# A change to a kernel

A Trainium2 kernel in raw Bass. Each change is traced through the code before it is run; then its result is given, and at the end why.

## The inputs

From the reference program:

~~~python
D_MODEL = 1024
BATCH = 1
SEQ = 256
DEPTH = 2
CHUNK = 64
D_MIX = D_MODEL
D_LRU = D_MIX // 2
LRU_BLOCKS = 8
LRU_BLOCK = D_LRU // LRU_BLOCKS
CONV_WIDTH = 4
LRU_C = 8.0
D_ATTN = D_MIX - D_LRU
HEAD_DIM = 64
N_Q_HEADS = D_ATTN // HEAD_DIM
N_KV_HEADS = 2
Q_PER_KV = N_Q_HEADS // N_KV_HEADS
D_KV = N_KV_HEADS * HEAD_DIM
WINDOW = 128
WINDOW_CHUNKS = WINDOW // CHUNK
BAND = WINDOW_CHUNKS * CHUNK
ROT_DIM = HEAD_DIM // 4
ROPE_THETA = 500000.0
MASK_VALUE = -1e30
OFF_GATE = D_LRU
OFF_Q = 2 * D_LRU
OFF_K = OFF_Q + D_ATTN
OFF_V = OFF_K + D_KV
D_IN = OFF_V + D_KV
D_FF = 2816
N_EXPERTS = 8
TOP_K = 2
D_FF_EXPERT = 2816
MOE_BLOCK = 256
N_DENSE = (DEPTH + 1) // 2
N_MOE = DEPTH // 2
DEEPNORM_ALPHA = (2 * DEPTH) ** 0.25
DEEPNORM_BETA = (8 * DEPTH) ** -0.25
LN_EPS = 1e-5
kernel_name = 'hybrid_rglru_swa_moe_deepnorm'
F32 = jnp.float32
~~~

The reference program's inputs, by name, type and shape:

~~~text
x: float32 [1, 256, 1024]
ln1_g: float32 [2, 1024]
ln1_b: float32 [2, 1024]
w_in: float32 [2, 1024, 1792]
conv_w: float32 [2, 4, 512]
conv_b: float32 [2, 512]
lru_wa: float32 [2, 8, 64, 64]
lru_ba: float32 [2, 512]
lru_wx: float32 [2, 8, 64, 64]
lru_bx: float32 [2, 512]
lru_lambda: float32 [2, 512]
attn_sink: float32 [2, 8]
w_out: float32 [2, 1024, 1024]
ln2_g: float32 [2, 1024]
ln2_b: float32 [2, 1024]
ffn_w_gate: float32 [1, 1024, 2816]
ffn_w_up: float32 [1, 1024, 2816]
ffn_w_down: float32 [1, 2816, 1024]
router_w: float32 [1, 1024, 8]
router_b: float32 [1, 8]
exp_w_gate: float32 [1, 8, 1024, 2816]
exp_w_up: float32 [1, 8, 1024, 2816]
exp_w_down: float32 [1, 8, 2816, 1024]
~~~

## The kernel

This version passes the check below. Parts that the changes do not touch are left out, as marked.

~~~python
from contextlib import ExitStack
import numpy as np
import concourse.bass as bass
from concourse import mybir
F32 = mybir.dt.float32
F32R = mybir.dt.float32r
I32 = mybir.dt.int32
U32 = mybir.dt.uint32
ALU = mybir.AluOpType
ACT = mybir.ActivationFunctionType
AX = mybir.AxisListType.X
P = 128
T = 256
NT = T // P
D = 1024
KT = D // P
DEPTH = 2
# ... lines 18 to 20 left out
HD = 64
# ... lines 22 to 28 left out
NE = 8
ALPHA = float((2 * DEPTH) ** 0.25)
# ... lines 31 to 36 left out
SLOTS = RAW + 2
# ... lines 38 to 41 left out
FFP = 3 * NCH
# ... lines 43 to 58 left out
GATHER_AFTER = {17: 0, 20: 1}
# ... lines 60 to 72 left out
FIRST_GATHER_AFTER = {25: 0, 28: 1}
# ... lines 74 to 77 left out
def home(J, i):
    if isinstance(J, int):
        r, at = divmod(J * FFP + i, SLOTS)
# ... lines 81 to 89 left out
WARM = {"start": 8, "x1": 5, "mixer": 0, "dense": 0, "last_mixer": 0, "tile": 4, "tile2": 2, "split": 3, "rank": 7,
# ... lines 91 to 94 left out
class Steps:
    def __init__(self, eng, sem):
        self.eng, self.sem, self.base, self.k = eng, sem, 0, 0
    def link(self, ins):
        self.mark(ins)
        self.settle()
    def mark(self, ins):
        self.k += 1
        ins.then_inc(self.sem, 1)
    def settle(self):
        self.eng.wait_ge(self.sem, self.base + self.k)
def build(nc, W, x_d, par_d, wbd_d, gb_d, cst_d, rt_d, out_d):
    with ExitStack() as ctx:
        def sb(name, shape, dt=F32):
            return ctx.enter_context(nc.sbuf_tensor(name, shape, dt))
        def sem(name):
            return ctx.enter_context(nc.semaphore(name))
        raw, low = [], []
        for s in range(RAW):
            with nc.sbuf_tensor(f"raw{s}", [P, PW], F32) as raw_piece:
                raw.append(raw_piece)
            low.append(sb(f"low{s}", [P, PW], F32R))
        whi = sb("whi", [P, SPLIT, PW], F32R)
        x = sb("x", [P, NT, D])
        with nc.sbuf_tensor("ah", [P, KT * T], F32R) as ah:
            pass
        xgh = sb("xgh", [P, KT, P], F32R)
        xg = sb("xg", [P, KT, NARROW])
        hT = sb("hT", [P, 2, 2 * P])
        al = sb("al", [P, KT * T], F32R)
        hth = sb("hth", [P, NT, FC], F32R)
        htl = sb("htl", [P, NT, FC], F32R)
        ident = sb("ident", [P, P])
        par = sb("par", [P, DEPTH, PARW])
        cs = sb("cs", [P, NT, 2, ROT])
        nsp = sb("nsp", [P, 5, DEPTH, CT])
        sm = sb("sm", [P, 5, 16])
        bnst = sb("bnst", [P, NT, 2, 6])
        mv = sb("mv", [P, NT, 2])
        rstd = sb("rstd", [P, NT])
        eps = sb("eps", [P, 1])
        extra_i = sb("extra_i", [P, 1], I32)
        jobs_i = sb("jobs_i", [P, NTAB], I32)
        junk = sb("junk", [P, 11])
        with nc.sbuf_tensor("scr", [P, 10384], F32) as scr:
            pass
        rtab = sb("rtab", [P, 3 * P + KT * NE + NE])
        msc = sb("msc", [P, 272])
        S = sb("S", [P, NT, P])
        ST = sb("ST", [P, NT, P], F32R)
        he = sb("he", [P, FC])
        yh = sb("yh", [P, D], F32R)
        yl = sb("yl", [P, D], F32R)
        with nc.sbuf_tensor("xT", [P, KT, T], F32) as xT:
            pass
        low_xT = sb("low_xT", [P, PW], F32R)
        tabs = sb("tabs", [P, 688])
        acc = sb("acc", [P, NT, D])
        with nc.sbuf_tensor("spare", [P, PW], F32) as spare:
# ... lines 154 to 159 stand in the diff
        xgl = al[:, 0:KT * P].rearrange("p (k s) -> p k s", k=KT)
        def region(first, n, pat=None, **kw):
            r = scr[:, first:first + n]
            return r.rearrange(pat, **kw) if pat else r
        wbd = region(0, 1024, pat="p (g c n) -> p g c n", g=2, c=CT)
# ... lines 165 to 174 left out
        gb = region(6160, 2048, pat="p (a n) -> p a n", a=2)
# ... lines 176 to 178 left out
        kT = region(9232, 640, pat="p (g t) -> p g t", g=NKV)
        vo = region(9872, 256, pat="p (t n) -> p t n", t=NT)
        ve = region(10128, 256, pat="p (t n) -> p t n", t=NT)
        hs = region(0, NT * FC, pat="p (t n) -> p t n", t=NT)
        tri = rtab[:, 0:P]
        ones = rtab[:, P:2 * P]
        iota = rtab[:, 2 * P:3 * P]
        rw = rtab[:, 3 * P:3 * P + KT * NE]
        rb = rtab[:, 3 * P + KT * NE:]
        def small(first, n, pat=None, **kw):
            r = msc[:, first:first + n]
            return r.rearrange(pat, **kw) if pat else r
        lg = small(0, 16, "p (t e) -> p t e", t=NT)
        mx8 = small(16, 16, "p (t e) -> p t e", t=NT)
        ix8 = small(32, 16, "p (t e) -> p t e", t=NT)
        ixf = small(48, 16, "p (t e) -> p t e", t=NT)
        oh = small(64, 32, "p (a t e) -> p a t e", a=2, t=NT)
        mk = small(96, 16, "p (t e) -> p t e", t=NT)
        tw = small(112, 8, "p (a t) -> p a t", a=4)
        wt_e = small(120, 16, "p (t e) -> p t e", t=NT)
        ps_e = small(136, 16, "p (t e) -> p t e", t=NT)
        wt = small(152, 2 * (NTAB + 1), "p (t e) -> p t e", t=NT)
        ps_ = small(188, 2 * NTAB, "p (t e) -> p t e", t=NT)
# ... lines 202 to 207 stand in the diff
        def tab(first, n=NE):
            return tabs[:, first:first + n]
        def grid(first):
            return tabs[:, first:first + NTAB * NE].rearrange("p (j e) -> p j e", j=NTAB)
        key, rank, small_e, job, cap = (tab(NE * i) for i in range(5))
# ... lines 213 to 221 left out
        bank = ctx.enter_context(nc.psum_tensor("bank", [P, 8, 512], F32))
        def piece_slot(s):
            if s < RAW:
                return raw[s][:, :]
            return spare[:, :] if s == RAW else xT[:, :, :].rearrange("p k t -> p (k t)")
# ... lines 227 to 243 left out
        gb_in = sem("gb_in")
        rt_in = sem("rt_in")
        warm_rdy = sem("warm_rdy")
        x_rdy = sem("x_rdy")
        xT_ps = sem("xT_ps")
# ... lines 249 to 271 left out
        y0_ps = sem("y0_ps")
        seed_rdy = sem("seed_rdy")
        res_rdy = sem("res_rdy")
        hT0_ps = sem("hT_ps_last_chunk_tile0")
        hTh0_rdy = sem("hTh_rdy_last_chunk_tile0")
# ... lines 277 to 284 stand in the diff
        pt_ps = sem("pt_ps")
        pt_sb = sem("pt_sb")
        pt2_sb = sem("pt2_sb")
        o_ps = sem("o_ps")
        seeded = sem("seeded")
# ... lines 290 to 295 left out
        std_rdy = sem("std_rdy")
# ... lines 297 to 302 left out
        lg_ps = sem("lg_ps")
        tw_in = sem("tw_in")
# ... lines 305 to 335 left out
        def xbank(t, g):
            return 6 * t + g
        @block.sync
        def _(sp):
# ... lines 340 to 351 left out
            for m in range(NJ * FFP):
# ... lines 353 to 355 left out
                elif m == RAW:
                    sp.wait_ge(o_ps, 2 * DEPTH)
                elif RAW < m < SLOTS:
                    sp.wait_ge(lg_ps, NT)
# ... lines 360 to 388 left out
            for n in range(2):
                sp.wait_ge(x_rdy, 2 * (2 * DEPTH - 1) * NT + n + 1)
# ... lines 391 to 394 left out
        def _(pool):
# ... lines 396 to 398 left out
            def low(p):
                for h in range(2):
                    pool.wait_ge(hi_rdy, 2 * p + h + 1)
                    nc.gpsimd.tensor_tensor(low_of(p)[:, h * HW:(h + 1) * HW], piece_slot(place(p)[0])[:, h * HW:(h + 1) * HW],
                                            whi[:, p % SPLIT, h * HW:(h + 1) * HW].bitcast(F32),
                                            ALU.subtract).then_inc(pool_lo, 1)
            def job_tables():
# ... lines 406 to 439 left out
                link(G.tensor_tensor(more2, cnt, cap, ALU.subtract))
# ... lines 441 to 443 left out
                link(G.tensor_tensor(pairs, by_e(ids), by_f(ids), ALU.subtract))
# ... lines 445 to 451 left out
                for at, on in ((at1, more1), (at2, more2)):
                    link(G.tensor_scalar(on, on, -99.0, 99.0, ALU.mult, ALU.add))
                    link(G.tensor_tensor(at, at, on, ALU.add))
                for g, at in ((in1, at1), (in2, at2)):
                    link(G.tensor_tensor(g, cols(iota[:, 0:NTAB]), rows(at), ALU.subtract))
# ... lines 457 to 467 left out
                link(G.tensor_tensor(off, part, off, ALU.subtract))
                def by_token(dst, values):
                    link(G.tensor_tensor(prod2, in0.unsqueeze(1).broadcast_to([P, NT, NTAB, NE]),
                                         values.unsqueeze(2).broadcast_to([P, NT, NTAB, NE]), ALU.mult))
                    link(G.tensor_tensor(prod2[:, :, :, 0:4], prod2[:, :, :, 0:4], prod2[:, :, :, 4:8], ALU.add))
                    link(G.tensor_tensor(prod2[:, :, :, 0:2], prod2[:, :, :, 0:2], prod2[:, :, :, 2:4], ALU.add))
                    return G.tensor_tensor(dst.unsqueeze(3), prod2[:, :, :, 0:1], prod2[:, :, :, 1:2], ALU.add)
                link(by_token(ps_, ps_e))
                G.tensor_tensor(ps_, ps_, off.unsqueeze(1).broadcast_to([P, NT, NTAB]), ALU.add).then_inc(tab_rdy, 1)
# ... lines 477 to 480 left out
            for l in range(DEPTH):
                if l:
                    pool.wait_ge(x_rdy, 4 * l * NT)
                pool.dma_start(scr[:, 0:1024], wbd_d[l]).then_inc(wbd_in, 16)
                if l == DEPTH - 1:
                    pool.wait_ge(ylru_rdy, 2 * DEPTH)
                    pool.dma_start(rtab[:], rt_d).then_inc(rt_in, 16)
                pool.wait_ge(pt_ps, 4 * (l + 1))
                pool.dma_start(gb.rearrange("p a n -> p (a n)"), gb_d[2 * l]).then_inc(gb_in, 16)
                if l == 0:
                    low(POOL_PIECES[0])
                pool.wait_ge(x_rdy, 2 * NT * (2 * l + 1))
                if l == 0:
# ... lines 494 to 499 stand in the diff
                    pool.wait_ge(gb_in, 16 * 4)
                    for n in range(2):
                        pool.wait_ge(xs_rdy, n + 1)
                        sl = acc[:, 0, n * 512:(n + 1) * 512]
                        nc.gpsimd.tensor_tensor(sl, sl, gbx[:, 1, n * 512:(n + 1) * 512], ALU.add).then_inc(xb_rdy, 1)
        @block.tensor
        def _(pe):
# ... lines 507 to 511 left out
            def transpose_x(ph, t, groups=(0, 1)):
                for g in groups:
                    if ph == 0:
                        pe.wait_ge(x_in[t], 16)
                        pe.wait_ge(ident_in, 16)
                    else:
                        pe.wait_ge(x_rdy, 2 * (NT * (ph - 1) + t) + g + 1)
                    for k in range(4):
                        last = nc.tensor.transpose(bank[:, xbank(t, g), k * P:(k + 1) * P],
                                                   x[:, t, (4 * g + k) * P:(4 * g + k + 1) * P], ident[:])
                    last.then_inc(xT_ps, 1)
            quiet = htl[:, :, :].rearrange("p t n -> p (t n)")
            def keep_warm(n, b, src=ah[:, 4 * T:4 * T + 512]):
                for _ in range(n):
                    nc.tensor.matmul(bank[:, b, :], src[:, 0:P], src, start=True, stop=True)
            def split_ready(ph, t, g):
                pe.wait_ge(xTl_rdy, 4 * ph + 2 * t + g + 1)
# ... lines 529 to 532 left out
            def mixer(l):
                p0 = l * (MIXP + FFP)
                def wslot(p):
                    s = p % SPLIT
                    return (whi[:, s, :].rearrange("p (k n) -> p k n", k=KT),
                            low_of(p).rearrange("p (k n) -> p k n", k=KT))
                def channels(p, b):
                    piece(p)
                    wh, wl = wslot(p)
                    for c in range(2):
                        for k in range(KT):
                            last = three(bank[:, b, c * T:(c + 1) * T], wh[:, k, c * P:(c + 1) * P],
                                         wl[:, k, c * P:(c + 1) * P], xTh[:, k, :], xTl[:, k, :], k == 0, k == KT - 1)
# ... lines 546 to 847 left out
            def between(i, J, wide, wide_before, wide_after, first, weight):
# ... lines 849 to 874 left out
                halves = FIRST_GATHER_AFTER if first else GATHER_AFTER
# ... lines 876 to 915 left out
            def narrow_job(J, n, wide_before, wide_after, weight):
# ... lines 917 to 921 left out
                def turn_h(c):
                    pe.wait_ge(h_rdy, J * NCH + (NT * NCH + c + 1))
                    for n in range(2):
                        last = nc.tensor.matmul(bank[n * NARROW:(n + 1) * NARROW, 6, 0:P],
                                                he[:, n * NARROW:(n + 1) * NARROW], ident[:], start=True, stop=True)
                    last.then_inc(hT_ps, 1)
                for i, (kind, c) in enumerate(FFORDER):
# ... lines 929 to 939 left out
                            last.then_inc(freed, 1)
                        if i == T_MID and h == 0:
                            turn_h(NCH - 1)
                    if i in T_AFTER:
# ... lines 944 to 967 stand in the diff
                nc.tensor.matmul(bank[:, 3, 0:NE], tri, mk[:, 0, :], start=True, stop=True)
                nc.tensor.matmul(bank[:, 3, NE:2 * NE], ones, mk[:, 0, :], start=True, stop=False)
                nc.tensor.matmul(bank[:, 3, NE:2 * NE], tri, mk[:, 1, :], start=False, stop=True).then_inc(pos_ps, 1)
                keep_warm(WARM["slots"], 4)
                nc.tensor.matmul(bank[:, 2, 0:NE], ones, mk[:, 0, :], start=True, stop=False)
                nc.tensor.matmul(bank[:, 2, 0:NE], ones, mk[:, 1, :], start=False, stop=True).then_inc(cnt_ps, 1)
            mixer(0)
            dense()
# ... lines 976 to 981 stand in the diff
                if J == NJ - 2:
                    extra = pe.value_load(extra_i[0:1, 0:1], min_val=0, max_val=EXTRA)
                if CLASSES[J] == "W":
                    wide_job(J, J // 2, J == 0)
# ... lines 986 to 988 left out
            def spread(jobs):
                pe.wait_ge(st_sb, jobs)
                pe.wait_ge(y_tail, 1)
                for t in range(NT):
                    for n in range(2):
                        pe.wait_ge(seeded1 if t else seeded, n + 1)
                        r = slice(n * NARROW, (n + 1) * NARROW)
# ... lines 996 to 1005 left out
        def _(act):
            act.dma_start(ident[:], cst_d[:, 0:P]).then_inc(ident_in, 16)
            def hi_half(p, h):
# ... lines 1009 to 1014 left out
                nc.scalar.activation(whi[:, p % SPLIT, h * HW:(h + 1) * HW], piece_slot(place(p)[0])[:, h * HW:(h + 1) * HW],
                                     ACT.Copy).then_inc(hi_rdy, 1)
# ... lines 1017 to 1019 left out
            def split_x(ph, t, groups=(0, 1)):
                for g in groups:
                    act.wait_ge(xT_ps, 4 * ph + 2 * t + g + 1)
                    nc.scalar.activation(xTh[:, 4 * g:4 * g + 4, t * P:(t + 1) * P],
                                         bank[:, xbank(t, g), :].rearrange("p (k t) -> p k t", k=4),
                                         ACT.Copy).then_inc(xTh_rdy, 1)
            def std(ph, then_hi):
                for t in range(NT):
                    act.wait_ge(var_rdy, NT * ph + t + 1)
                    if ph == 0:
                        act.wait_ge(eps_rdy, 1)
                    nc.scalar.activation(rstd[:, t:t + 1], mv[:, t, 1:2], ACT.Sqrt, bias=eps[:, 0:1]).then_inc(std_rdy, 1)
                    if t == 0 and then_hi:
                        hi_half(then_hi, 1)
# ... lines 1034 to 1044 stand in the diff
                    split_x(0, 0, (0,))
                    hi_half(0, 0)
                    split_x(0, 0, (1,))
                    hi_half(0, 1)
                    split_x(0, 1)
                    hi(1)
                    act.wait_ge(nsp_rdy, 1)
                    nc.scalar.activation(nsp[:, 2], nsp[:, 1], ACT.Exp, scale=-1.0).then_inc(nsp_e, 1)
                hi(p0 + 2)
                def rows_out(j, b, o):
                    act.wait_ge(used, 2 * (p0 + j + 1))
                    nc.scalar.activation(qkv[:, :, o * 256:(o + 1) * 256],
                                         bank[:, b, :].rearrange("p (t n) -> p t n", t=NT),
                                         ACT.Copy).then_inc(qkv_sb, 1)
                    hi(p0 + j + 3)
                def sigmoids(cp):
                    for g in range(2):
                        b = cp if g == 0 else 7 - cp
                        act.wait_ge(gate_ps, 4 * l + 2 * cp + g + 1)
                        for c in range(2):
                            o = TAPS * CT + (1 + g) * CT + 2 * cp + c
                            last = nc.scalar.activation(ri[:, g, 2 * cp + c, :], bank[:, b, c * T:(c + 1) * T],
# ... lines 1067 to 1070 left out
                for t in range(NT):
                    nc.scalar.activation(qkv[:, t, 0:512], bank[:, 2 + t, :], ACT.Copy).then_inc(qkv_sb, 1)
                hi(p0 + 4)
                for j in range(2):
                    act.wait_ge(used, 2 * (p0 + j + 3))
                    nc.scalar.activation(up[:, 2 * j:2 * j + 2, TAPS:TAPS + T],
                                         bank[:, j, :].rearrange("p (c t) -> p c t", c=2), ACT.Copy).then_inc(u_sb, 1)
# ... lines 1078 to 1083 left out
                for g in range(2):
                    for c in (2 * g, 2 * g + 1):
                        nc.scalar.activation(avec[:, c, :], ri[:, 0, c, :], ACT.Exp, scale=nsp[:, 0, l, c:c + 1])
                    for c in (2 * g, 2 * g + 1):
                        last = nc.scalar.activation(tmp[:, c, :], ri[:, 0, c, :], ACT.Tanh,
                                                    scale=nsp[:, 1, l, c:c + 1])
                    last.then_inc(at_rdy, 1)
                nc.scalar.activation(junk[:, 7 + l:8 + l], ident[:, 0:1], ACT.Sqrt)
# ... lines 1092 to 1101 left out
                nc.scalar.activation(kT[:, :, CH:CH + T], bank[:, 2, :].rearrange("p (g t) -> p g t", g=NKV),
                                     ACT.Copy).then_inc(qT_sb, 1)
                for b in range(2):
                    nc.scalar.activation(qT[:, 2 * b:2 * b + 2, :], bank[:, 3 + b, :].rearrange("p (r t) -> p r t", r=2),
                                         ACT.Copy).then_inc(qT_sb, 1)
# ... lines 1107 to 1111 left out
                nc.scalar.activation(ve[CH:P, 1, :], qkv[CH:P, 0, 640:768], ACT.Copy).then_inc(v_sb, 1)
                act.wait_ge(ylru_rdy, 2 * l + 2)
                nc.scalar.activation(xTh[:, 2:4, :], tmp[:, 2:4, :], ACT.Copy).then_inc(yh_rdy, 1)
# ... lines 1115 to 1125 left out
                for b in range(2):
                    act.wait_ge(pt_ps, 4 * l + b + 1)
                    nc.scalar.activation(pt[:, b], bank[:, SB[b], :].rearrange("p (r q) -> p r q", r=4),
                                         ACT.Copy).then_inc(pt_sb, 1)
                hi(p0 + 9)
                for g in range(2):
                    act.wait_ge(o_ps, 2 * l + g + 1)
                    nc.scalar.activation(xTh[:, 4 + 2 * g:6 + 2 * g, :],
                                         bank[:, g, :].rearrange("p (r t) -> p r t", r=2), ACT.Copy).then_inc(yh_rdy, 1)
# ... lines 1135 to 1139 left out
            def dense():
                def high_h(c):
                    act.wait_ge(hT_ps, c + 1)
                    nc.scalar.activation(hbuf[c % 2][0], bank[:, 6:8, 0:FC], ACT.Copy).then_inc(hTh_rdy, 1)
                def high_last(t):
# ... lines 1145 to 1148 left out
                    nc.scalar.activation(hbuf[(NCH - 1) % 2][0][:, t, :], bank[:, 6 + t, 0:FC],
                                         ACT.Copy).then_inc(hTh_rdy if t else hTh0_rdy, 1)
                nc.scalar.activation(junk[:, 4:5], ident[:, 0:1], ACT.Silu)
                for i in range(FFP):
# ... lines 1153 to 1167 left out
                    if i < NT:
                        act.wait_ge(x_rdy, 2 * (i + 1))
                        for n in range(2):
                            nc.scalar.activation(bank[:, 2 + 2 * i + n, :], x[:, i, n * 512:(n + 1) * 512], ACT.Copy,
                                                 scale=ALPHA).then_inc(seed_rdy, 1)
# ... lines 1173 to 1179 left out
                    if i == T_MID:
                        nc.scalar.activation(junk[:, 1:2], ident[:, 0:1], ACT.Sqrt)
                std(1, MIXP + FFP + 1)
            mixer(0)
            dense()
            mixer(1)
# ... lines 1186 to 1191 stand in the diff
                for b in range(2):
                    act.wait_ge(xg_ps, 2 * J + b + 1)
                    nc.scalar.activation(xgh[:, 4 * b:4 * b + 4], bank[:, 4 + b, :].rearrange("p (k s) -> p k s", k=4),
                                         ACT.Copy).then_inc(xgh_rdy, 1)
            def rows_out(J):
                act.wait_ge(tab_rdy, 3)
                act.wait_ge(xg_ps, 2 * J + 1)
                nc.scalar.activation(xr, bank[:, 4, :], ACT.Copy).then_inc(xr_sb, 1)
            def rows_narrow(J):
                act.wait_ge(xg_ps, 2 * J + 2)
                nc.scalar.activation(xg[:].rearrange("p (n j) s -> p n j s", n=2),
                                     bank[:, 5, :].rearrange("p (j n s) -> p n j s", j=4, n=2),
                                     ACT.Copy).then_inc(xg_sb, 1)
            def expert_split(J, n, i, h):
# ... lines 1206 to 1209 left out
                nc.scalar.activation(whi[:, q % SPLIT, h * HW:(h + 1) * HW], piece_slot(home(J, i)[0])[:, h * HW:(h + 1) * HW],
                                     ACT.Copy).then_inc(hi_rdy, 1)
            def copy_ST(J, weighted=False):
                act.wait_ge(st_ps, J + 1)
                if weighted:
                    nc.scalar.activation(ws, bank[:, 7, NT * P:NT * P + 1], ACT.Copy).then_inc(ws_sb, 1)
                nc.scalar.activation(ST[:], bank[:, 7, 0:2 * P].rearrange("p (t n) -> p t n", t=NT),
                                     ACT.Copy).then_inc(st_sb, 1)
            def y_high(J, wide_before):
                if wide_before:
                    nc.scalar.activation(yh[:], bank[:, 2:4, :].rearrange("p b n -> p (b n)"), ACT.Copy).then_inc(yh_sb, 1)
                else:
                    nc.scalar.activation(yh[:, 0:512], bank[:, 2, :], ACT.Copy).then_inc(yh_sb, 1)
            def wide_job(J, n, first):
                def high_h(c):
                    act.wait_ge(hT_ps, NCH + J * NCH + c + 1)
                    nc.scalar.activation(hth[:, c % 2, :], bank[:, 6, 0:FC], ACT.Copy).then_inc(hTh_rdy, 1)
# ... lines 1227 to 1251 left out
            def narrow_job(J, n, wide_before, next_wide):
# ... lines 1253 to 1255 left out
                def turned(c):
                    act.wait_ge(hT_ps, J * NCH + (NCH + c + 1))
                    nc.scalar.activation(hT[:, c % 2, 0:P], bank[:, 6, 0:P], ACT.Copy).then_inc(hT_sb, 1)
# ... lines 1259 to 1283 left out
            nc.scalar.activation(junk[:, 5:6], ident[:, 0:1], ACT.Silu)
# ... lines 1285 to 1294 left out
            for n in range(2):
                nc.scalar.activation(bank[:, LB[n], :], acc[:, 0, n * 512:(n + 1) * 512], ACT.Copy).then_inc(seeded, 1)
            act.wait_ge(freed, extra * FFP + NJ // 2 * FFP)
            act.wait_ge(ws_sb, extra + 1)
            nc.scalar.activation(y32, bank[:, 2, :], ACT.Copy, scale=ws).then_inc(y_tail, 1)
            nc.scalar.activation(junk[:, 3:4], ident[:, 0:1], ACT.Sqrt)
            for t in range(NT):
                act.wait_ge(var_last, t + 1)
                nc.scalar.activation(rstd[:, t:t + 1], mv[:, t, 1:2], ACT.Sqrt, bias=eps[:, 0:1]).then_inc(std_rdy, 1)
            act.wait_ge(rs_rdy, 1)
            for n in range(2):
                act.wait_ge(xc_rdy, n + 1)
                nc.scalar.activation(acc[:, 0, n * 512:(n + 1) * 512], bank[:, LB[n], :], ACT.Copy,
                                     scale=rstd[:, 0:1]).then_inc(xs_rdy, 1)
# ... lines 1309 to 1312 left out
        def _(dve):
            chain = Steps(dve, dve_step)
            link = chain.link
            V = nc.vector
            def lo_half(p, h):
# ... lines 1318 to 1321 left out
                V.tensor_tensor(low_of(p)[:, h * HW:(h + 1) * HW], piece_slot(place(p)[0])[:, h * HW:(h + 1) * HW],
                                whi[:, p % SPLIT, h * HW:(h + 1) * HW].bitcast(F32),
                                ALU.subtract).then_inc(lo_rdy, 3 if after_pool else 1)
# ... lines 1325 to 1327 left out
            def split_x(ph, t, groups=(0, 1)):
                for g in groups:
                    dve.wait_ge(xTh_rdy, 4 * ph + 2 * t + g + 1)
                    V.tensor_tensor(xTl[:, 4 * g:4 * g + 4, t * P:(t + 1) * P],
# ... lines 1332 to 1341 stand in the diff
                for y, at in halves(t):
                    V.scalar_tensor_tensor(y, x[:, t, at], ALPHA, y, ALU.mult, ALU.add).then_inc(res_rdy, 1)
            def norm(ph, last_piece):
                def sums(t):
                    if t == 0:
                        dve.wait_ge(y0_ps, ph + 1)
                    else:
                        dve.wait_ge(used, 2 * last_piece)
                    for n, (y, at) in enumerate(halves(t)):
                        chain.mark(V.bn_stats(bnst[:, t, n, :], y))
                def stats(t):
                    chain.settle()
                    V.bn_aggr(mv[:, t, :], bnst[:, t].rearrange("p a b -> p (a b)")).then_inc(var_rdy, 1)
# ... lines 1355 to 1360 stand in the diff
                    link(V.reciprocal(rstd[:, t:t + 1], rstd[:, t:t + 1]))
                    for y, at in halves(t):
                        V.scalar_tensor_tensor(x[:, t, at], y, rstd[:, t:t + 1], gb[:, 1, at],
                                               ALU.mult, ALU.add).then_inc(x_rdy, 1)
                sums(0)
                stats(0)
                scale(0)
                if ph == 0:
                    lo_half(last_piece, 1)
                if ph < 2:
                    split_x(ph + 1, 0)
                sums(1)
                stats(1)
# ... lines 1374 to 1381 stand in the diff
                link(V.tensor_scalar(nsp[:, 0], lam, -1.0, None, ALU.mult))
                V.tensor_tensor(nsp[:, 1], nsp[:, 0], lam, ALU.max).then_inc(nsp_rdy, 1)
            def softplus_series():
                dve.wait_ge(nsp_e, 1)
                y, s, s2, q = nsp[:, 2], nsp[:, 3], nsp[:, 4], nsp[:, 1]
                link(V.tensor_scalar(s2, y, 2.0, None, ALU.add))
                link(V.reciprocal(s2, s2))
# ... lines 1389 to 1398 left out
            def mixer(l):
# ... lines 1400 to 1407 left out
                chain.k += 3
                dve.wait_ge(dve_step, chain.base + chain.k)
# ... lines 1410 to 1421 left out
                chain.mark(V.tensor_scalar(sm[:, 4, :], sink, -1.0, None, ALU.mult))
                lo(p0 + 3)
                lo(p0 + 4)
                for j in range(2):
                    dve.wait_ge(u_sb, 2 * l + j + 1)
                    for tap in range(TAPS):
                        for c in (2 * j, 2 * j + 1):
                            w = pl[:, tap * CT + c:tap * CT + c + 1]
                            src = up[:, c, 1 + tap:1 + tap + T]
                            if tap == 0:
                                V.tensor_scalar(uc[:, c, :], src, w, pl[:, TAPS * CT + c:TAPS * CT + c + 1],
                                                ALU.mult, ALU.add).then_inc(chain.sem, 1)
                                chain.k += 1
                            else:
                                dve.wait_ge(chain.sem, chain.base + chain.k - 1)
                                ins = V.scalar_tensor_tensor(uc[:, c, :], src, w, uc[:, c, :], ALU.mult, ALU.add)
                                if tap == TAPS - 1:
                                    ins.then_inc(uc_rdy, 1)
                                    if c % 2 == 0:
                                        dve.wait_ge(chain.sem, chain.base + chain.k)
                                else:
                                    ins.then_inc(chain.sem, 1)
# ... lines 1444 to 1453 left out
                for t in range(NT):
                    link(V.tensor_tensor(heads[:, t, :, 0:8], ropa[:, t, :, 0:8], ropb[:, t, :, 8:16], ALU.subtract))
                    link(V.tensor_tensor(heads[:, t, :, 8:16], ropa[:, t, :, 8:16], ropb[:, t, :, 0:8], ALU.add))
                    for g in range(NKV):
                        src = qkv[:, t, 512 + g * HD:512 + (g + 1) * HD].unsqueeze(1).broadcast_to([P, 2, HD])
# ... lines 1459 to 1473 left out
                def low_y(g):
                    if g:
                        dve.wait_ge(yh_rdy, 3 * l + 1)
                    V.tensor_tensor(xTl[:, 2 * g:2 * g + 2, :], tmp[:, 2 * g:2 * g + 2, :],
                                    xTh[:, 2 * g:2 * g + 2, :].bitcast(F32), ALU.subtract).then_inc(yl_rdy, 1)
# ... lines 1479 to 1517 left out
                for heads_in in ((0, 1, 2), (3,)):
# ... lines 1519 to 1522 left out
                    for b in heads_in:
                        V.tensor_tensor(pr[:, b], pr[:, b],
                                        sm[:, 2, 4 * b:4 * b + 4].unsqueeze(2).broadcast_to([P, 4, P]),
# ... lines 1526 to 1530 left out
                for g in range(2):
                    lo_half(p0 + 9, g)
                    dve.wait_ge(yh_rdy, 3 * l + 2 + g)
                    V.tensor_tensor(xTl[:, 4 + 2 * g:6 + 2 * g, :], bank[:, g, :].rearrange("p (r t) -> p r t", r=2),
                                    xTh[:, 4 + 2 * g:6 + 2 * g, :].bitcast(F32), ALU.subtract).then_inc(yl_rdy, 1)
# ... lines 1536 to 1541 left out
            def dense():
                def low_h(c):
                    dve.wait_ge(hTh_rdy, c + 1)
                    hh, hl = hbuf[c % 2]
                    V.tensor_tensor(hl, bank[:, 6:8, 0:FC], hh.bitcast(F32), ALU.subtract).then_inc(hTl_rdy, 1)
                def low_last(t):
# ... lines 1548 to 1552 left out
                    V.tensor_tensor(hl[:, t, :], bank[:, 6 + t, 0:FC], hh[:, t, :].bitcast(F32),
                                    ALU.subtract).then_inc(hTl_rdy if t else hTl0_rdy, 1)
# ... lines 1555 to 1565 left out
                    lo_half(MIXP + i + 2, 0)
                    if i == T_MID:
                        low_last(1)
                    lo_half(MIXP + i + 2, 1)
                norm(1, MIXP + FFP)
# ... lines 1571 to 1593 stand in the diff
            link(V.tensor_tensor(ps_e, bank[:, 3, 0:2 * NE].rearrange("p (t e) -> p t e", t=NT), far[:], ALU.add))
            def tables():
                dve.wait_ge(cnt_ps, 1)
                link(V.tensor_copy(cnt, bank[:, 2, 0:NE]))
                dve.wait_ge(tw_e, 1)
                link(V.tensor_scalar(tw[:, 2, :], tw[:, 1, :], 1.0, None, ALU.add))
                link(V.reciprocal(tw[:, 2, :], tw[:, 2, :]))
                link(V.tensor_tensor(tw[:, 3, :], tw[:, 1, :], tw[:, 2, :], ALU.mult))
                for t in range(NT):
                    link(V.tensor_scalar(wt_e[:, t], oh[:, 0, t, :], tw[:, 2, t:t + 1], None, ALU.mult))
                    ins = V.scalar_tensor_tensor(wt_e[:, t], oh[:, 1, t, :], tw[:, 3, t:t + 1], wt_e[:, t],
# ... lines 1605 to 1609 left out
            def one_hot(places, n):
                for t in range(NT):
                    ins = V.tensor_scalar(S[:, t, 0:n], iota[:, 0:n], places[t], None, ALU.is_equal)
                ins.then_inc(S_rdy, 1)
            def rows_wide(J, n):
                for b in range(2):
                    dve.wait_ge(xgh_rdy, 2 * n + b + 1)
                    V.tensor_tensor(xgl[:, 4 * b:4 * b + 4], bank[:, 4 + b, :].rearrange("p (k s) -> p k s", k=4),
                                    xgh[:, 4 * b:4 * b + 4].bitcast(F32), ALU.subtract).then_inc(xgl_rdy, 1)
# ... lines 1619 to 1622 left out
            def expert_split(n, i, h):
# ... lines 1624 to 1627 left out
                V.tensor_tensor(low_slot(s)[:, h * HW:(h + 1) * HW], piece_slot(s)[:, h * HW:(h + 1) * HW],
                                whi[:, q % SPLIT, h * HW:(h + 1) * HW].bitcast(F32), ALU.subtract).then_inc(lo_rdy, 1)
            def y_low(J, wide_before):
                dve.wait_ge(yh_sb, J)
                if wide_before:
                    V.tensor_tensor(yl[:], bank[:, 2:4, :].rearrange("p b n -> p (b n)"), yh[:].bitcast(F32),
                                    ALU.subtract).then_inc(yl_sb, 1)
                else:
                    V.tensor_tensor(yl[:, 0:512], bank[:, 2, :], yh[:, 0:512].bitcast(F32),
                                    ALU.subtract).then_inc(yl_sb, 1)
            def wide_job(J, n, first):
# ... lines 1639 to 1641 left out
                def low_h(c):
                    dve.wait_ge(hTh_rdy, NCH + n * NCH + c + 1)
                    V.tensor_tensor(htl[:, c % 2, :], bank[:, 6, 0:FC], hth[:, c % 2, :].bitcast(F32),
                                    ALU.subtract).then_inc(hTl_rdy, 1)
# ... lines 1646 to 1707 left out
            with dve.If(extra > 0):
                with dve.Fori(0, extra) as x_:
                    chain.base, chain.k = x_ * LINKS + c0, 0
                    dve.wait_ge(st_ps, x_ + NJ)
                    V.tensor_copy(wn.unsqueeze(2), wt[:, :, bass.ds(x_ + (NJ + 1), 1)]).then_inc(wn_rdy, 1)
# ... lines 1713 to 1717 left out
            chain.sem, chain.base, chain.k = dve_tail, 0, 0
# ... lines 1719 to 1724 left out
            for t in range(NT):
# ... lines 1726 to 1729 left out
                V.bn_aggr(mv[:, t, :], bnst[:, t].rearrange("p a b -> p (a b)")).then_inc(var_last, 1)
            dve.wait_ge(gb_in, 16 * 4)
            dve.wait_ge(var_last, NT)
            for t in range(NT):
                dve.wait_ge(std_rdy, NT * 3 + t + 1)
                V.reciprocal(rstd[:, t:t + 1], rstd[:, t:t + 1]).then_inc(rs_rdy, 1)
                for n in range(2):
                    y = bank[:, LB[2 * t + n], :]
                    ins = V.scalar_tensor_tensor(y, y, mv[:, t, 0:1], gbx[:, 0, n * 512:(n + 1) * 512],
# ... lines 1739 to 1745 left out
            for n in range(2):
                V.scalar_tensor_tensor(acc[:, 1, n * 512:(n + 1) * 512], bank[:, LB[2 + n], :], rstd[:, 1:2],
                                       gbx[:, 1, n * 512:(n + 1) * 512], ALU.mult, ALU.add).then_inc(x_rdy, 1)
def pack_weights(v):
    W = np.empty((NPIECE, P, PW), np.float32)
    at = 0
# ... lines 1752 to 1763 left out
    for l in range(DEPTH):
        wi = v["w_in"][l].reshape(KT, P, 7, 256)
        wq = v["w_in"][l].reshape(2, 4, P, 7 * 256)[:, :, :, 1024:1536]
        for h in range(2):
            W[at] = wq[h].transpose(1, 0, 2).reshape(P, PW)
            at += 1
        for j in (0, 1, 6, 2, 3):
            W[at] = wi[:, :, j].transpose(1, 0, 2).reshape(P, PW)
            at += 1
        wo = v["w_out"][l].reshape(4, 2, P, D)
        for j in range(4):
            W[at] = wo[j].transpose(1, 0, 2).reshape(P, PW)
            at += 1
        if l == 0:
            ff(v["ffn_w_gate"][0], v["ffn_w_up"][0], v["ffn_w_down"][0], at)
            at += FFP
        else:
            for e in range(NE):
                ff(v["exp_w_gate"][0, e], v["exp_w_up"][0, e], v["exp_w_down"][0, e], at)
                at += FFP
    return W
def kernel(**inputs):
    import concourse.bacc as bacc
    from concourse.bass_utils import run_bass_kernel_spmd as run
    v = {k: np.asarray(a) for k, a in inputs.items()}
    W = pack_weights(v)
    x = v["x"].reshape(NT, P, D)
    par = np.zeros((P, DEPTH, PARW), np.float32)
    wbd = np.zeros((DEPTH, P, 2, CT, P), np.float32)
    for l in range(DEPTH):
        cols = [v["conv_w"][l].reshape(TAPS * CT, P), v["conv_b"][l].reshape(CT, P), v["lru_ba"][l].reshape(CT, P),
                v["lru_bx"][l].reshape(CT, P), v["lru_lambda"][l].reshape(CT, P)]
        par[:, l, 0:CHANW] = np.concatenate(cols, 0).T
        s = v["attn_sink"][l].reshape(4, 2).T.reshape(8)
# ... lines 1798 to 1803 left out
    gb = np.empty((2 * DEPTH, P, 2, D), np.float32)
    for l in range(DEPTH):
        for a in range(2):
            gb[2 * l + a, :, 0] = v[f"ln{a + 1}_g"][l]
            gb[2 * l + a, :, 1] = v[f"ln{a + 1}_b"][l]
    cst = np.zeros((P, P + 64), np.float32)
    cst[:, 0:P] = np.eye(P)
    inv = (500000.0 ** (-np.arange(0, ROT, 2, dtype=np.float32) / np.float32(ROT))).astype(np.float32)
    ang = (np.arange(T, dtype=np.float32)[:, None] * inv[None, :]).reshape(NT, P, ROT // 2)
    tab = cst[:, P:].reshape(P, NT, 2, 2, ROT // 2)
    for a, fn in enumerate((np.cos, np.sin)):
        tab[:, :, a] = fn(ang).transpose(1, 0, 2)[:, :, None, :]
    rt = np.zeros((P, 3 * P + KT * NE + NE), np.float32)
    rt[:, 0:P] = np.triu(np.ones((P, P)), 1)
    rt[:, P:2 * P] = 1.0
    rt[:, 2 * P:3 * P] = np.arange(P)
    rt[:, 3 * P:3 * P + KT * NE] = v["router_w"][0].reshape(KT, P, NE).transpose(1, 0, 2).reshape(P, KT * NE)
    rt[:, 3 * P + KT * NE:] = v["router_b"][0]
    nc = bacc.Bacc("TRN2", target_bir_lowering=False, num_devices=1, dynamic_dma_scratch_size=1024)
    arrays = {"W": W, "x_d": x, "par_d": par, "wbd_d": wbd.reshape(DEPTH, P, 1024),
              "gb_d": gb.reshape(2 * DEPTH, P, 2 * D), "cst_d": cst, "rt_d": rt}
    arrays = {k: np.ascontiguousarray(a) for k, a in arrays.items()}
    aps = [nc.dram_tensor(k, a.shape, F32, kind="ExternalInput").ap() for k, a in arrays.items()]
    out = nc.dram_tensor("out_d", (NT, P, D), F32, kind="ExternalOutput").ap()
    build(nc, *aps, out)
    r = run(nc, [arrays], core_ids=[0])
    return r.results[0]["out_d"].reshape(1, T, D)
~~~

## The check

Each version is built for the chip and then run in the instruction-level simulator with its race detector on. The run must end, and the outputs must be finite and agree with the reference within bounds. A version can fail by a data race, a semaphore race, a deadlock, NaN or inf, wrong values, a read of memory that it has not written, or a refusal by the build. The simulator fills memory that was never written with NaN and refuses most reads of bytes that still belong to an earlier tile.

## Change 1, to the kernel above

~~~diff
--- before.py
+++ after.py
@@ -154,6 +154,7 @@
             pass
         low_spare = sb("low_spare", [P, PW], F32R)
         gbx = spare[:, :].rearrange("p (a n) -> p a n", a=2)
+        yc = x[:, 1, :]
         xTh = ah[:, :].rearrange("p (k t) -> p k t", k=KT)
         xTl = al[:, :].rearrange("p (k t) -> p k t", k=KT)
         xr = tabs[:, 0:512]
@@ -202,6 +203,7 @@
         wc = small(224, 2)
         pc = small(226, 2)
         cnt = small(228, NE)
+        shift = small(260, NE)
         wn = small(256, 2)
         ws = small(258, 1)
         far = small(240, 16, "p (t e) -> p t e", t=NT)
@@ -277,8 +279,11 @@
         hTl0_rdy = sem("hTl_rdy_last_chunk_tile0")
         eps_rdy = sem("eps_rdy")
         xTa_rdy = sem("xTa_rdy")
+        yc_rdy = sem("yc_rdy")
+        ys_rdy = sem("ys_rdy")
+        sh_ps = sem("sh_ps")
+        sh_sb = sem("sh_sb")
         v_sb = sem("v_sb")
-        xTb_rdy = sem("xTb_rdy")
         yh_sb = sem("yh_sb")
         acc0_rdy = sem("acc0_rdy")
         p_rdy = sem("p_rdy")
@@ -494,6 +499,10 @@
                     pool.dma_start(gb.rearrange("p a n -> p (a n)"), gb_d[1]).then_inc(gb_in, 16)
                     low(POOL_PIECES[1])
                 else:
+                    for n in range(2):
+                        at = slice(n * 512, (n + 1) * 512)
+                        pool.wait_ge(ys_rdy, n + 1)
+                        nc.gpsimd.tensor_tensor(x[:, 1, at], x[:, 1, at], gb[:, 1, at], ALU.add).then_inc(x_rdy, 1)
                     job_tables()
                     pool.wait_ge(freed, LAST_SPARE + (NJ // 2 - 1) * FFP + 1)
                     pool.dma_start(gbx.rearrange("p a n -> p (a n)"), gb_d[3]).then_inc(gb_in, 16)
@@ -944,24 +953,38 @@
                         turn_h(T_AFTER[i])
                     between(i, J, False, wide_before, wide_after, False, weight)
             def router():
+                def by_group(t, g, src, col, col0):
+                    for k in range(4 * g, 4 * g + 4):
+                        last = nc.tensor.matmul(bank[:, 3, col * NE:(col + 1) * NE], src[:, k, col0:col0 + P],
+                                                rw[:, k * NE:(k + 1) * NE], start=k == 0, stop=k == KT - 1)
+                    return last
                 def logits(t):
                     for g in range(2):
-                        if t == 1 and g == 1:
-                            pe.wait_ge(xTb_rdy, 1)
-                        else:
-                            pe.wait_ge(xTa_rdy, 2 * t + g + 1)
-                        for k in range(4 * g, 4 * g + 4):
-                            last = nc.tensor.matmul(bank[:, 3, (3 + t) * NE:(4 + t) * NE], xT[:, k, t * P:(t + 1) * P],
-                                                    rw[:, k * NE:(k + 1) * NE], start=k == 0, stop=k == KT - 1)
+                        pe.wait_ge(xTa_rdy, 2 * t + g + 1)
+                        last = by_group(t, g, xT, 3 + t, t * P)
                     last.then_inc(lg_ps, 1)
                 keep_warm(WARM["last_mixer"], 6)
                 transpose_x(3, 0)
                 pe.wait_ge(rt_in, 16)
                 keep_warm(WARM["tile"], 3, quiet)
                 logits(0)
-                keep_warm(WARM["tile2"], 6, quiet)
-                transpose_x(3, 1)
-                keep_warm(WARM["split"], 4, quiet)
+                for g in range(2):
+                    for k in range(4):
+                        at = (4 * g + k) * P
+                        last = nc.tensor.transpose(bank[:, xbank(0, g), k * P:(k + 1) * P], gb[:, 1, at:at + P], ident[:])
+                    last.then_inc(sh_ps, 1)
+                for g in range(2):
+                    pe.wait_ge(yc_rdy, g + 1)
+                    if g == 1:
+                        pe.wait_ge(sh_sb, 1)
+                        by_group(0, 0, xT, 5, P)
+                        pe.wait_ge(sh_sb, 2)
+                        by_group(0, 1, xT, 5, P).then_inc(sh_ps, 1)
+                    for k in range(4):
+                        at = (4 * g + k) * P
+                        last = nc.tensor.transpose(bank[:, xbank(1, g), k * P:(k + 1) * P], yc[:, at:at + P], ident[:])
+                    last.then_inc(xT_ps, 1)
+                keep_warm(1, 4, quiet)
                 logits(1)
                 keep_warm(WARM["rank"], 4)
                 pe.wait_ge(mk_rdy, 1)
@@ -976,6 +999,7 @@
             mixer(1)
             router()
             pe.wait_ge(S_rdy, 1)
+            pe.wait_ge(x_rdy, 2 * NT * 3)
             gather(0, WIDE)
             gather(1, WIDE)
             for J in range(NJ):
@@ -1034,11 +1058,21 @@
                     if ph < 2:
                         split_x(ph + 1, t)
                     if ph == 2:
-                        for g in range(2 - t):
+                        for g in range(2):
                             act.wait_ge(xT_ps, 12 + 2 * t + g + 1)
                             nc.scalar.activation(xT[:, 4 * g:4 * g + 4, t * P:(t + 1) * P],
                                                  bank[:, xbank(t, g), :].rearrange("p (k t) -> p k t", k=4),
                                                  ACT.Copy).then_inc(xTa_rdy, 1)
+                        for g in range(2):
+                            at = slice(g * 512, (g + 1) * 512)
+                            if t == 0:
+                                act.wait_ge(sh_ps, g + 1)
+                                nc.scalar.activation(xT[:, 4 * g:4 * g + 4, P:2 * P],
+                                                     bank[:, xbank(0, g), :].rearrange("p (k t) -> p k t", k=4),
+                                                     ACT.Copy).then_inc(sh_sb, 1)
+                            else:
+                                act.wait_ge(yc_rdy, 3)
+                                nc.scalar.activation(x[:, 1, at], yc[:, at], ACT.Copy, scale=rstd[:, 1:2]).then_inc(ys_rdy, 1)
             def mixer(l):
                 p0 = l * (MIXP + FFP)
                 if l == 0:
@@ -1186,6 +1220,7 @@
             nc.scalar.activation(junk[:, 6:7], ident[:, 0:1], ACT.Exp)
             act.wait_ge(tw_in, 1)
             nc.scalar.activation(tw[:, 1, :], tw[:, 0, :], ACT.Exp).then_inc(tw_e, 1)
+            act.wait_ge(x_rdy, 2 * NT * 3)
             for t in range(NT):
                 nc.scalar.activation(acc[:, t, :], x[:, t, :], ACT.Copy, scale=ALPHA).then_inc(acc0_rdy, 1)
             def rows_wide(J, n):
@@ -1332,10 +1367,6 @@
                                     bank[:, xbank(t, g), :].rearrange("p (k t) -> p k t", k=4),
                                     xTh[:, 4 * g:4 * g + 4, t * P:(t + 1) * P].bitcast(F32),
                                     ALU.subtract).then_inc(xTl_rdy, 1)
-            def copy_x(t):
-                dve.wait_ge(xT_ps, 12 + 2 * t + 2)
-                V.tensor_copy(xT[:, 4:8, t * P:(t + 1) * P],
-                              bank[:, xbank(t, 1), :].rearrange("p (k t) -> p k t", k=4)).then_inc(xTb_rdy, 1)
             def halves(t):
                 return [(bank[:, 2 + 2 * t + n, :], slice(n * 512, (n + 1) * 512)) for n in range(2)]
             def residual(t):
@@ -1355,6 +1386,13 @@
                 def scale(t):
                     dve.wait_ge(var_rdy, NT * ph + t + 1)
                     dve.wait_ge(gb_in, 16 * (ph + 1))
+                    if ph == 2 and t == 1:
+                        for y, at in halves(t):
+                            V.scalar_tensor_tensor(yc[:, at], y, mv[:, t, 0:1], gb[:, 0, at], ALU.subtract,
+                                                   ALU.mult).then_inc(yc_rdy, 1)
+                        dve.wait_ge(std_rdy, NT * ph + t + 1)
+                        V.reciprocal(rstd[:, t:t + 1], rstd[:, t:t + 1]).then_inc(yc_rdy, 1)
+                        return
                     for y, at in halves(t):
                         chain.mark(V.scalar_tensor_tensor(y, y, mv[:, t, 0:1], gb[:, 0, at], ALU.subtract, ALU.mult))
                     dve.wait_ge(std_rdy, NT * ph + t + 1)
@@ -1374,8 +1412,6 @@
                 scale(1)
                 if ph < 2:
                     split_x(ph + 1, 1)
-                else:
-                    copy_x(1)
             def softplus():
                 dve.wait_ge(par_in, 16)
                 lam = par[:, :, TAPS * CT + 3 * CT:TAPS * CT + 4 * CT]
@@ -1571,23 +1607,28 @@
             mixer(0)
             dense()
             mixer(1)
+            dve.wait_ge(rt_in, 16)
+            def places(t):
+                chain.mark(V.max(mx8[:, t, :], lg[:, t, :]))
+                chain.settle()
+                chain.mark(V.max_index(ix8[:, t, :].bitcast(U32), mx8[:, t, :], lg[:, t, :]))
+            dve.wait_ge(lg_ps, 1)
+            link(V.tensor_tensor(lg[:, 0, :], bank[:, 3, 3 * NE:4 * NE], rb, ALU.add))
+            places(0)
             lo_half(STREAM, 0)
+            dve.wait_ge(sh_ps, 3)
+            link(V.tensor_tensor(shift, bank[:, 3, 5 * NE:6 * NE], rb, ALU.add))
             dve.wait_ge(lg_ps, NT)
-            dve.wait_ge(rt_in, 16)
-            link(V.tensor_tensor(lg[:], bank[:, 3, 3 * NE:5 * NE].rearrange("p (t e) -> p t e", t=NT),
-                                 rb.unsqueeze(1).broadcast_to([P, NT, NE]), ALU.add))
-            for t in range(NT):
-                chain.mark(V.max(mx8[:, t, :], lg[:, t, :]))
+            dve.wait_ge(yc_rdy, 3)
+            link(V.scalar_tensor_tensor(lg[:, 1, :], bank[:, 3, 4 * NE:5 * NE], rstd[:, 1:2], shift, ALU.mult, ALU.add))
+            places(1)
             chain.settle()
-            for t in range(NT):
-                chain.mark(V.max_index(ix8[:, t, :].bitcast(U32), mx8[:, t, :], lg[:, t, :]))
-            chain.settle()
-            V.tensor_tensor(tw[:, 0, :], mx8[:, :, 1], mx8[:, :, 0], ALU.subtract).then_inc(tw_in, 1)
             link(V.tensor_copy(ixf[:], ix8[:].bitcast(U32)))
             ids = iota[:, 0:NE].unsqueeze(1).unsqueeze(1).broadcast_to([P, 2, NT, NE])
             picks = ixf[:, :, 0:2].rearrange("p t a -> p a t").unsqueeze(3).broadcast_to([P, 2, NT, NE])
             link(V.tensor_tensor(oh[:], ids, picks, ALU.is_equal))
             V.tensor_tensor(mk[:], oh[:, 0], oh[:, 1], ALU.add).then_inc(mk_rdy, 1)
+            V.tensor_tensor(tw[:, 0, :], mx8[:, :, 1], mx8[:, :, 0], ALU.subtract).then_inc(tw_in, 1)
             dve.wait_ge(mk_rdy, 1)
             link(V.tensor_scalar(far[:], mk[:], -BIG, BIG, ALU.mult, ALU.add))
             dve.wait_ge(pos_ps, 1)
~~~

### Trace

1. The hunks in order.
 - Names: `yc = x[:, 1, :]`; `shift = small(260, NE)`, msc columns 260..267; new semaphores `yc_rdy`, `ys_rdy`, `sh_ps`, `sh_sb`; `xTb_rdy` removed.
 - Pool, l = 1: adds `gb[:, 1]` into `x[:, 1]` in halves, incrementing `x_rdy`.
 - PE router: `by_group`; 8 transposes of `gb[:, 1]` into banks 0 and 1; shift logits into bank 3, column group 5; `yc` transposes into banks 6 and 7; `logits(1)`.
 - PE waits `x_rdy` 12 before the gathers.
 - ACT `std(2)`: two copies per tile on `xTa_rdy`, shift copies into `xT[.., P:2P]`, then scaling of `x[:, 1]`.
 - ACT waits `x_rdy` 12 before seeding `acc`.
 - DVE: `copy_x` removed; `scale(1)` of ph 2 writes `yc` and returns early; `lg` is formed per tile; the `tw[:, 0]` subtraction moves after `mk`.

2. Space and legality. `shift` ends at 268 of `msc`'s 272. Its neighbours are `ws` at 258, `wn` at 256..257, `far` at 240..255 and `cnt` at 228..235, so nothing overlaps. Pool adds only SBUF operands. The DVE forms take one PSUM tensor (`y` or bank 3) and otherwise SBUF operands. Column group 5 is bank columns 40..47. All are legal.

3. Does ACT overwrite `x[:, 1]` while PE still transposes `yc`? ACT's t = 1 pass first waits `xT_ps` 12+2+0+1 = 15, then 16. Those counts come from the last `yc` transpose of each half, so both reads are over before `act.wait_ge(yc_rdy, 3)`. Closed by the wait for 16.

4. Are banks 0 and 1 reused too early? `logits(0)` waits `xTa_rdy` 1 and 2, incremented by ACT's copies out of banks 0 and 1. The `gb` transposes follow on PE. PE has no `gb_in` wait of its own, but `x_rdy` 9 and 10 come from DVE after `dve.wait_ge(gb_in, 48)`. The order holds.

5. The shift path through `xT[:, :, P:2P]`, by hand.
 - ACT, t = 0: after `sh_ps` 1 it writes `xT[:, 0:4, P:2P]`, `sh_sb` = 1. After `sh_ps` 2 it writes `xT[:, 4:8, P:2P]`, `sh_sb` = 2.
 - PE, g = 0: waits `yc_rdy` 1, transposes into bank 6, `xT_ps` = 15.
 - PE, g = 1: waits `yc_rdy` 2 and `sh_sb` 1, then `by_group(0, 0, xT, 5, P)` reads `xT[:, 0:4, P:2P]`. It waits `sh_sb` 2, and `by_group(0, 1, ...)` reads `xT[:, 4:8, P:2P]`, `sh_ps` = 3. Bank 7 is then transposed, `xT_ps` = 16.
 - ACT, t = 1, g = 0: waits `var_rdy` 6, then `xT_ps` 15, and writes `xT[:, 0:4, P:2P]`.
 What orders that write after PE's read of the same bytes? `xT_ps` 15 is incremented before `by_group(0, 0)` is issued. The next PE count after that read is `sh_ps` 3, which ACT never awaits; its next wait, `xT_ps` 16, comes after the write. Nothing orders the pair. For g = 1 the wait for 16 does cover the read of `xT[:, 4:8, P:2P]`. Group 0 is a write-after-read data race.

6. Bank 3. DVE waits `lg_ps` 1 and reads `bank[:, 3, 24:32]`. PE, with no wait on that read, writes `bank[:, 3, 40:48]` once `yc_rdy` reaches 2. That count precedes the DVE read. DVE's later read of columns 40..47 after `sh_ps` 3 is likewise unordered against `logits(1)` writing columns 32..39. The Trainium skill's PSUM page states that a TensorE write and a VectorE read of one bank and quadrant at once is an error even at disjoint columns. Both pairs lack the ordering; the passing code read the bank only after `lg_ps` 2 and wrote next after `mk_rdy`. These are further B faults, though an actual overlap depends on timing.

7. Accumulation in bank 3. The shift group starts at k = 0 and stops at k = 7, with only transposes to banks 6 and 7 around it. `logits(1)` starts afterwards. No second start falls inside an open group, so the sums survive.

8. The arithmetic. tile 1 = `yc` * rstd + `gb[:, 1]`, so its logits are rstd*(yc·rw) + gb[:, 1]·rw + rb. `shift` holds the last two terms; the `lg[:, 1, :]` line supplies the first. Every partition of `gb` holds the same row, so the transposed copy suits all tokens. Values agree. `yc_rdy` 3 covers the reciprocal before both readers.

9. The `x_rdy` counts. Norms 0 and 1 bring 8. Norm 2, t = 0, brings 10. With the early `return`, 11 and 12 come only from Pool's new adds. What stands ahead of them on Pool? For l = 1: `pool.wait_ge(x_rdy, 2 * NT * (2 * l + 1))` = 2*2*3 = 12, unchanged just above the `if l == 0:`. Pool waits for 12 before the two instructions that would take the count from 10 to 12. The output waits of 13 and 14 confirm that no other source fills the gap. PE and ACT also wait for 12. This hang is certain once the earlier work drains.

10. Which comes first? The `xT` pair of step 5 needs only `xT_ps` 15, `yc_rdy` 2 and `sh_sb` 1, all reachable at `x_rdy` = 10. Does Pool's block hold them back? `yc` comes from DVE after `gb_in` 48, a load issued before the blocked wait. `sh_ps` and `sh_sb` pass between PE and ACT. Both racing accesses therefore execute before the engines run dry.

11. Weighing. Among the faults independent of the schedule are the unordered read and write of `xT[:, 0:4, P:2P]`, and Pool waiting for its own increments. The race is met earlier, and a detector working from semaphore order should report it before the simulator finds every engine stuck. If the detector needs real overlap it may miss the pair, and the hang would then be the result. The forecast is a data race, with deadlock as the close second.

Verdict before the run: it fails with a data race (chance of passing: 2 in 100).

### Result

The version failed with a data race.

~~~text
RaceCondition: Single-core race (core 0)
WRITE(xT) without proper synchronization with prior op READ(xT) which is PE instruction #1882, but this WRITE is only synchronized with PE instructions through #1881.
Prior Instruction I-4924 :  PE Matmult wait:S[sh_sb]>=1 out=[dt.float32@bank_set+1576:[[4096, 128], [1, 8]]] in=[dt.float32@rtab_set+384:[[456, 128], [1, 8]], dt.float32@xT_set+128:[[2048, 128], [1, 128]]] start_tensor_calc=True stop_tensor_calc=False tile_size=(128, 128) tile_position=(0, 0) 
Current Instruction I-9461 : ACT Activation wait:S[xT_ps]>=15 out=[dt.float32@xT_set+128:[[2048, 128], [256, 4], [1, 128]]] in=[dt.float32@bank_set+3072:[[4096, 128], [1, 512]], 0, 1, 0] func=ActivationFunctionType.Copy  update:S[xTa_rdy]++1
~~~

## Trying a fix

Step 5 found it: ACT I-9461 writes `xT[:, 0:4, P:2P]` on `xT_ps` 15, ordered through PE #1881; I-4924, PE #1882, is the `sh_sb` 1 read. ACT needs `sh_ps` 3. Steps 9 and 6 are mended too: Pool waits for 10, and DVE reads bank 3 after `lg_ps` NT.

~~~diff
--- before.py
+++ after.py
@@ -495,5 +495,5 @@
                 if l == 0:
                     low(POOL_PIECES[0])
-                pool.wait_ge(x_rdy, 2 * NT * (2 * l + 1))
+                pool.wait_ge(x_rdy, 2 * NT * (2 * l + 1) - 2 * l)
                 if l == 0:
                     pool.dma_start(gb.rearrange("p a n -> p (a n)"), gb_d[1]).then_inc(gb_in, 16)
@@ -1061,4 +1061,6 @@
                         for g in range(2):
                             act.wait_ge(xT_ps, 12 + 2 * t + g + 1)
+                            if t == 1 and g == 0:
+                                act.wait_ge(sh_ps, 3)
                             nc.scalar.activation(xT[:, 4 * g:4 * g + 4, t * P:(t + 1) * P],
                                                  bank[:, xbank(t, g), :].rearrange("p (k t) -> p k t", k=4),
@@ -1613,11 +1615,10 @@
                 chain.settle()
                 chain.mark(V.max_index(ix8[:, t, :].bitcast(U32), mx8[:, t, :], lg[:, t, :]))
-            dve.wait_ge(lg_ps, 1)
+            lo_half(STREAM, 0)
+            dve.wait_ge(lg_ps, NT)
             link(V.tensor_tensor(lg[:, 0, :], bank[:, 3, 3 * NE:4 * NE], rb, ALU.add))
             places(0)
-            lo_half(STREAM, 0)
             dve.wait_ge(sh_ps, 3)
             link(V.tensor_tensor(shift, bank[:, 3, 5 * NE:6 * NE], rb, ALU.add))
-            dve.wait_ge(lg_ps, NT)
             dve.wait_ge(yc_rdy, 3)
             link(V.scalar_tensor_tensor(lg[:, 1, :], bank[:, 3, 4 * NE:5 * NE], rstd[:, 1:2], shift, ALU.mult, ALU.add))
~~~

`sh_ps` 3 follows both shift reads and needs only `sh_sb` 1 and 2 and `yc_rdy` 2, all reachable before the new ACT wait. Pool passes at 10 and supplies 11 and 12. After `lg_ps` NT, PE leaves bank 3 alone until `mk_rdy`. The split first stands before the logits wait, as in the passing code. The main risk is a left-out use of `x_rdy` or of a bank that the first message hid. Chance of passing: 84 in 100.

The patched version passed the check.

The pass confirms that `sh_ps` 3 closes the reported pair; the patched version was not run on a chip. It cures the race, with slightly more order than needed, since 3 also follows `by_group(0, 1, xT, 5, P)`. The Pool and bank 3 hunks were not tested alone. `lg_ps` NT gives up tile 0's early `places(0)`. Both `by_group` calls could instead stand before the first `yc` transpose.

## Why change 1 failed

The rule is the message's: a write needs a synchronization that covers the prior read. An increment does not cover what its engine issues after it, so a count reached before the read was issued cannot order the later write. Before the change, `xT[:, :, P:2 * P]` received only tile 1's own transpose at this point, and PE read it after that copy.

A chip would be exposed too. The Trainium skill's overview states that engines run in parallel and synchronize only through semaphores. ACT can start while PE still awaits `yc_rdy` 2, which would give wrong shift logits; not run on a chip.

The trace in hindsight. The forecast was right about the race. Step 5 decided it, and its counts recompute. The first run confirms step 10's conclusion that both accesses are reached.

Step 9's hang stands in the failing version's code: Pool waits for 2*2*3 = 12 while only 10 can arrive. The run ended at the race, so no deadlock was reported. In the patched version Pool waits for 12 - 2 = 10 at l = 1 and then supplies 11 and 12 itself.

Step 6's bank 3 pairs were not reported either. The patched version orders them: DVE first reads the logits after `lg_ps` NT, and PE next writes bank 3 after `mk_rdy`. The pass does not show that the check would have caught them.

To carry over. When a change parks a temporary in a buffer's not yet filled part, check that the waits, directly or through another engine, order the later filler after the temporary's last read. When increments move to another engine, check that this engine does not first wait for the total they complete.
